# A change to a kernel

A Trainium2 kernel in Tile. Each change is traced through the code before it is run; then its result is given, and at the end why.

## The inputs

From the reference program:

~~~python
D_MODEL = 1024
BATCH = 1
SEQ = 256
DEPTH = 2
D_MIX = D_MODEL
HEAD_DIM = 64
RET_HEADS = 4
RET_WIDTH = RET_HEADS * HEAD_DIM
RET_CHUNK = 128
ROPE_BASE = 10000.0
NSA_HEADS = 8
NSA_KV_HEADS = 2
NSA_GROUP = NSA_HEADS // NSA_KV_HEADS
NSA_WIDTH = NSA_HEADS * HEAD_DIM
NSA_KV_WIDTH = NSA_KV_HEADS * HEAD_DIM
CMP_LEN = 32
CMP_STRIDE = 16
SEL_LEN = 64
N_SELECT = 16
WINDOW = 512
NSA_QBLOCK = 64
N_BRANCH = 3
FORCE_SCORE = 1.0e4
LRU_WIDTH = D_MIX - RET_WIDTH - NSA_WIDTH
LRU_BLOCKS = 4
LRU_BLOCK_DIM = LRU_WIDTH // LRU_BLOCKS
CONV_WIDTH = 4
LRU_C = 8.0
DEEPNORM_ALPHA = (2.0 * DEPTH) ** 0.25
DEEPNORM_BETA = (8.0 * DEPTH) ** -0.25
LN_EPS = 1e-5
IN_SIZES = (RET_WIDTH,) * 4 + (NSA_WIDTH,) + (NSA_KV_WIDTH,) * 6 + (NSA_WIDTH, NSA_HEADS * N_BRANCH, LRU_WIDTH, LRU_WIDTH)
D_IN = sum(IN_SIZES)
IN_SPLIT_POINTS = tuple(int(v) for v in np.cumsum(IN_SIZES)[:-1])
N_MIXERS = 2
DSW_GROUPS = ((128, 1), (512, 4), (2048, 16))
DSW_N_GROUPS = len(DSW_GROUPS)
def setup_inputs(seed=0):
    out = dict(first_inputs(seed))
    for name, value in second_inputs(seed + 1).items():
        if name != "x":
            out[name + "_2"] = value
    return out
def setup_inputs(seed=0):
    import zlib
    import numpy as np
    out = dict(_drawn_inputs(seed))
    spreads = {}
    factors = {'nsa_cmp_pos': 4.6,
     'lru_conv_b': 4.727,
     'lru_b_a': 8.0,
     'lru_b_x': 8.0,
     'norm_mix_2': 6.167,
     'norm_ffn_2': 3.516,
     'a_q_gain_2': 8.0,
     'a_k_gain_2': 8.0,
     'b_q_gain_2': 8.0,
     'b_k_gain_2': 8.0}
    for name, (base, spread) in spreads.items():
        noise = np.random.default_rng([zlib.crc32(name.encode()), seed]).standard_normal(out[name].shape)
        drawn = base * np.exp(spread * noise) if base else spread * noise
        out[name] = __import__('jax').numpy.asarray(drawn.astype(out[name].dtype))
    for name, factor in factors.items():
        out[name] = (out[name] * factor).astype(out[name].dtype)
    return out
~~~

## The kernel

This version passes the check below. Parts that the changes do not touch are left out, as marked.

~~~python
import math
from contextlib import ExitStack
import numpy as np
import concourse.bass as bass
import concourse.tile as tile
from concourse import mybir
F32 = mybir.dt.float32
F32R = mybir.dt.float32r
AF = mybir.ActivationFunctionType
OP = mybir.AluOpType
AX = mybir.AxisListType
S, D, DEPTH, DFF = 256, 1024, 2, 4096
ALPHA = (2.0 * DEPTH) ** 0.25
LN_EPS, RMS_EPS = 1e-5, 1e-6
NEG = -1e30
BIG = 3.0e38
NSA_C0 = 1024
REL_BUCKETS, REL_MAX = 32, 2048
def _pair(c0):
    return np.concatenate([np.r_[c0 + 64 * r:c0 + 64 * r + 64, c0 + 64 * (4 + r):c0 + 64 * (4 + r) + 64]
                           for r in range(4)])
def _chunks():
    r8 = list(range(8))
    halves = (r8[:4], r8[4:])
    ng, nq = _pair(2304), _pair(1024)
    out = {}
    for l in range(DEPTH):
# ... lines 28 to 40 left out
        out["B", l, "ng1"] = ("w_in", l, r8, ng[256:])
        for i, rows in enumerate(((0, 1), (6, 7), (2, 3), (4, 5))):
            out["O", l, i] = ("w_out", l, list(rows), np.r_[0:1024])
    for i in range(DEPTH):
        if i == 0:
            for s in range(4):
                for b, n in enumerate("qkv"):
                    cols = np.concatenate([b * 1536 + g * 512 + s * 128 + np.arange(128) for g in range(3)])
                    for j in (0, 1):
                        out["d" + n, s, j] = ("a_w_qkv_2", 0, halves[j], cols)
            for j in range(2):
                out["do", j] = ("a_w_o_2", 0, [2 * j, 2 * j + 1], np.r_[0:1024])
        else:
            for s in range(4):
                cols = np.r_[256 * s:256 * s + 256]
                for j in (0, 1):
                    out["mqk", s, j] = ("b_w_qkv_2", 0, halves[j], np.r_[cols, 1024 + cols])
                out["mv", s] = ("b_w_qkv_2", 0, r8, 2048 + cols)
            for j in range(4):
                out["mo", j] = ("b_w_o_2", 0, [2 * j, 2 * j + 1], np.r_[0:1024])
        for c in range(16):
            out["f1", i, c] = ("ffn_w1_2", i, r8, np.r_[256 * c:256 * c + 256])
            out["f2", i, c] = ("ffn_w2_2", i, [2 * c, 2 * c + 1], np.r_[0:1024])
    return out
CHUNKS = _chunks()
OFFS, _o = {}, 0
for _k, (_a, _l, _r, _c) in CHUNKS.items():
    OFFS[_k] = (_o, len(_r), len(_c))
    _o += 128 * len(_r) * len(_c)
W_TOTAL = _o
T_COS, T_SIN, T_NSIN = 0, 64, 128
T_DEC, T_MASK, T_CM, T_VT, T_BD = 192, 1216, 1472, 1504, 1552
T_N = 2064
P_POS, P_CW, P_CB, P_BA, P_BX, P_LAM, P_GAIN, P_G = 0, 128, 144, 148, 152, 156, 160, 164
P_N = 196
def _wrow(name, l, r):
    if name == "w_out" and 2 <= r < 6:
        return _pair(256)[(r - 2) * 128:(r - 1) * 128]
    return np.arange(r * 128, r * 128 + 128)
def _pack_weights(inp):
    w = np.empty(W_TOTAL, np.float32)
    for k, (a, l, rows, cols) in CHUNKS.items():
        off, nk, n = OFFS[k]
        m = 64 * nk * n
        for i in range(2):
            r = np.stack([_wrow(a, l, x) for x in rows[i * nk // 2:(i + 1) * nk // 2]], axis=1)
            w[off + i * m:off + i * m + m] = np.asarray(inp[a])[l][r.reshape(-1)][:, cols].reshape(-1)
    return w
def _table():
# ... lines 90 to 98 left out
    for h in range(4):
        g = math.log(1.0 - 2.0 ** (-5.0 - h))
        d = q[None] - p[:, None]
        t[:, T_DEC + 256 * h:T_DEC + 256 * h + 256] = np.where(d >= 0, np.exp(np.maximum(d, 0) * g), 0.0) * 0.125
    t[:, T_MASK:T_MASK + 256] = np.where(128 + p[:, None] >= q[None], 0.0, NEG)
    for i in range(2):
        n = np.arange(16)
        ok = (16 * n[None] + 31 <= (p + 128 * i)[:, None]) & (n[None] < 15)
        t[:, T_CM + 16 * i:T_CM + 16 * i + 16] = np.where(ok, 0.0, NEG)
        v = np.full((128, 8, 3), 0.5, np.float32)
        v[:, :, 0] = np.where(p + 128 * i >= 31, 0.5, 0.0)[:, None]
        t[:, T_VT + 24 * i:T_VT + 24 * i + 24] = v.reshape(128, 24)
    bd = np.zeros((2, 4, 16, 4, 2, 64), np.float32)
    for g in range(2):
        for r in range(4):
            bd[g, r, :, r, g] = 1.0
    t[:, T_BD:T_BD + 512] = bd.reshape(128, 512)
    return np.concatenate([np.eye(128, dtype=np.float32), t], axis=1)
def _bucket(dist):
    n = np.maximum(dist, 0)
    nf = np.maximum(n, 1).astype(np.float32)
    half = REL_BUCKETS // 2
    large = half + (np.log(nf / np.float32(half)) / np.float32(math.log(REL_MAX / half))
                    * np.float32(REL_BUCKETS - half)).astype(np.int32)
    return np.where(n < half, n, np.minimum(large, REL_BUCKETS - 1))
def _onehot():
    o = np.zeros((33, 4, 384), np.float32)
    for m in range(384):
        d = 255 - m
        for g in range(4):
            ok = d >= 0 and (d <= 128 if g == 0 else d % (1, 4, 16, 1)[g] == 0)
            o[int(_bucket(np.array(d))) if ok else 32, g, m] = 1.0
    return o.reshape(33, 4 * 384)
def _pack_params(inp):
    f = {k: np.asarray(v) for k, v in inp.items()}
    p = np.empty((128, P_N), np.float32)
    for l in range(DEPTH):
        for kv in range(2):
            a = f["nsa_cmp_pos"][l, kv].reshape(16, 2, 64).transpose(2, 1, 0).reshape(64, 32)
            c = P_POS + 64 * l + 32 * kv
            p[:64, c:c + 32] = a
            p[64:, c:c + 32] = a
        p[:, P_CW + 8 * l:P_CW + 8 * l + 8] = f["lru_conv_w"][l].reshape(4, 2, 128).transpose(2, 1, 0).reshape(128, 8)
        for c, n in ((P_CB, "lru_conv_b"), (P_BA, "lru_b_a"), (P_BX, "lru_b_x"), (P_LAM, "lru_lambda")):
            p[:, c + 2 * l:c + 2 * l + 2] = f[n][l].reshape(2, 128).T
    for i, n in enumerate(("a_q_gain_2", "a_k_gain_2", "b_q_gain_2", "b_k_gain_2")):
        p[:64, P_GAIN + i] = f[n][0]
        p[64:, P_GAIN + i] = f[n][0]
    for i, (n, l) in enumerate((("norm_mix_2", 0), ("norm_ffn_2", 0), ("norm_mix_2", 1), ("norm_ffn_2", 1))):
        p[:, P_G + 8 * i:P_G + 8 * i + 8] = f[n][l].reshape(8, 128).T
    return p
def _pack(inp):
    f = {k: np.asarray(v) for k, v in inp.items()}
    x = f["x"].reshape(S, D)
    bd = np.zeros((128, DEPTH, 2, 2, 128), np.float32)
    for l in range(DEPTH):
        for i, n in enumerate(("lru_w_a", "lru_w_x")):
            for b in range(4):
                o = 64 * (b % 2)
                bd[o:o + 64, l, i, b // 2, o:o + 64] = f[n][l, b]
    rel = np.full((33, 24), NEG, np.float32)
    rel[:32] = f["rel_bias_2"]
    cw = f["nsa_cmp_w"].reshape(DEPTH, 2, 16, 128, 64).transpose(0, 3, 1, 2, 4).reshape(DEPTH, 128, 2048)
    return {
        "wts": _pack_weights(f),
        "xT": np.ascontiguousarray(x.reshape(S, 8, 128).transpose(2, 1, 0)).reshape(128, 8 * S),
        "xn": x.reshape(2, 128, D),
        "par": _pack_params(f),
        "tab": _table(),
        "onehot": _onehot(),
        "rel": rel,
        "bd": bd.reshape(128, DEPTH * 512),
        "cw": np.ascontiguousarray(cw),
        "lng": f["ln_g"],
# ... lines 173 to 175 left out
    def __init__(self, hs, ls, per, n):
        self.hs, self.ls, self.per, self.n = hs, ls, per, n
    def h(self, k):
        i, j = divmod(k, self.per)
        return self.hs[i][:, j * self.n:(j + 1) * self.n]
    def l(self, k):
        i, j = divmod(k, self.per)
        return self.ls[i][:, j * self.n:(j + 1) * self.n]
BANKS = {"acc": 2, "o": 1, "s": 3, "t": 2}
OUT_TAGS = ("acc", "acc", "o", "t")
EARLY = (0, 1)
TLSIM = True
R_BUFS = 4
W_BUFS = 7
E2_BUFS = 8
Y_BUFS = 4
PR_BUFS = 4
PT_BUFS = 4
LONG_BUFS = 6
def body(ctx, tc, a, out, stop=None):
    nc = tc.nc
    V, A, T, G = nc.vector, nc.scalar, nc.tensor, nc.gpsimd
    wts = a["wts"]
    cst = ctx.enter_context(tc.tile_pool(name="cst", bufs=1))
    wp = ctx.enter_context(tc.tile_pool(name="wp", bufs=3))
    ap_ = ctx.enter_context(tc.tile_pool(name="act", bufs=1))
    sp = ctx.enter_context(tc.tile_pool(name="small", bufs=3))
    ctx1 = ctx.enter_context(ExitStack())
    one = ctx1.enter_context(tc.tile_pool(name="block1", bufs=1))
    ps = ctx.enter_context(tc.tile_pool(name="ps", bufs=4, space=bass.MemoryType.PSUM))
    dr = ctx.enter_context(tc.tile_pool(name="dr", bufs=1, space=bass.MemoryType.DRAM))
    def e2(name="e2"):
        return ap_.tile([128, 512], F32, name=name, tag="e2", bufs=E2_BUFS)
    def bank(tag, name):
        return ps.tile([128, 512], F32, name=name, tag=tag, bufs=BANKS[tag])
    def small(n, name):
        return sp.tile([128, n], F32, name=name, tag=name)
    def load(key):
        off, nk, n = OFFS[key]
        per = nk // 2
        hs, ls = [], []
        for i in range(2):
            raw = wp.tile([128, 1024], F32, name="wr", tag="wr", bufs=R_BUFS)
            r = raw[:, :per * n]
            nc.sync.dma_start(r, bass.AP(tensor=wts.tensor, offset=wts.offset + off + i * 128 * per * n,
                                         ap=[[per * n, 128], [1, per * n]]))
            h = wp.tile([128, 1024], F32R, name="wh", tag="wh", bufs=W_BUFS)
            l = wp.tile([128, 1024], F32R, name="wl", tag="wl", bufs=W_BUFS)
            split(h[:, :per * n], l[:, :per * n], r)
            hs.append(h)
            ls.append(l)
        return Chunk(hs, ls, per, n)
    def mm3(o, sh, sl, mh, ml, start, stop):
        T.matmul(o, sh, mh, start=start, stop=False)
        T.matmul(o, sh, ml, start=False, stop=False)
        T.matmul(o, sl, mh, start=False, stop=stop)
    def new_xT():
        return (ap_.tile([128, 8, S], F32R, name="xh", tag="xh"), ap_.tile([128, 8, S], F32R, name="xl", tag="xl"))
    def split(h, l, src):
        A.activation(h, src, AF.Copy)
        V.tensor_tensor(l, src, h.bitcast(F32), op=OP.subtract)
    xh, xl = new_xT()
    first = []
    for i in range(4):
        x0 = e2("xT0")
        nc.sync.dma_start(x0, a["xT"][:, 512 * i:512 * i + 512])
        split(xh[:, 2 * i:2 * i + 2], xl[:, 2 * i:2 * i + 2], x0.rearrange("p (k s) -> p k s", k=2))
        if i % 2 == 0:
            first.append(load(("A1", 0, i // 2)))
    ident = cst.tile([128, 128], F32, name="ident")
    tab = one.tile([128, T_N], F32, name="tab")
    par = cst.tile([128, P_N], F32, name="par")
    nc.sync.dma_start(ident, a["tab"][:, :128])
    nc.sync.dma_start(tab[:, :T_DEC], a["tab"][:, 128:128 + T_DEC])
    xn = [cst.tile([128, D], F32, name=f"xn{t}") for t in range(2)]
    rel = cst.tile([33, 24], F32, name="rel")
    mask = tab[:, T_MASK:T_MASK + 256]
    nhalf = cst.tile([128, 16], F32, name="nhalf")
    G.memset(nhalf, -0.5)
    bias_d = dr.tile([40, 384], F32, name="bias_d")
    sp4 = cst.tile([128, 4], F32, name="sp4")
    nsp4 = cst.tile([128, 4], F32, name="nsp4")
    hb = cst.tile([128, 8], F32, name="hb")
    gains = cst.tile([128, 2], F32, name="gains")
    def setup():
        nc.sync.dma_start(par, a["par"])
        nc.sync.dma_start(tab[:, T_DEC:], a["tab"][:, 128 + T_DEC:])
        nc.sync.dma_start(rel, a["rel"])
        for t in range(2):
            nc.sync.dma_start(xn[t], a["xn"][t])
        lam = par[:, P_LAM:P_LAM + 4]
        V.tensor_scalar(hb, par[:, P_BA:P_BA + 8], 0.5, None, op0=OP.mult)
        nlam, e, z, z2, s_ = (small(4, n) for n in ("nlam", "lame", "lamz", "lamz2", "lams"))
        V.tensor_scalar(nlam, lam, -1.0, None, op0=OP.mult)
        V.tensor_tensor(e, lam, nlam, op=OP.min)
        A.activation(e, e, AF.Exp)
        V.tensor_scalar(z, e, 2.0, None, op0=OP.add)
        V.reciprocal(z, z)
        V.tensor_tensor(z, z, e, op=OP.mult)
        V.tensor_tensor(z2, z, z, op=OP.mult)
        V.memset(s_, 1.0 / 19)
        for j in range(8, -1, -1):
            V.tensor_tensor(s_, s_, z2, op=OP.mult)
            V.tensor_scalar(s_, s_, 1.0 / (2 * j + 1), None, op0=OP.add)
        V.tensor_tensor(s_, s_, z, op=OP.mult)
        V.tensor_scalar(nlam, nlam, 0.0, 4.0, op0=OP.max, op1=OP.mult)
        V.scalar_tensor_tensor(sp4, s_, 8.0, nlam, op0=OP.mult, op1=OP.add)
        V.tensor_scalar(nsp4, sp4, -1.0, None, op0=OP.mult)
        for i in range(2):
            c = P_GAIN + 2 * i
            V.scalar_tensor_tensor(gains[:, i:i + 1], par[:, c:c + 1], 0.125, par[:, c + 1:c + 2],
                                   op0=OP.mult, op1=OP.mult)
    def biases():
        for g in range(4):
            m = 8 if g < 3 else 16
            c0 = 8 * g if g < 3 else 0
            oh = e2("oh")
            nc.sync.dma_start(oh[:33, :384], a["onehot"][:, g * 384:(g + 1) * 384])
            b_ps = bank("t", "bps")
            T.matmul(b_ps[:m, :384], rel[:, c0:c0 + m], oh[:33, :384], start=True, stop=True)
            b_sb = e2("bsb")
            A.activation(b_sb[:m, :384], b_ps[:m, :384], AF.Copy)
            nc.sync.dma_start(bias_d[8 * g:8 * g + m, :], b_sb[:m, :384])
    def bias_rows(dst, rows):
        for k, (row, n) in enumerate(rows):
            src = bias_d[row:row + 1, :]
            for b in range(4):
                nc.sync.dma_start(dst[32 * b:32 * b + 32, k * n:k * n + n],
                                  bass.AP(tensor=src.tensor, offset=src.offset + 96 - 32 * b,
                                          ap=[[1, 32], [384, n], [1, 256]]))
        V.stream_shuffle(dst, dst, [31 - i for i in range(32)])
    def a_proj(chunks, out_, t):
        ks = [(c, k) for c in chunks for k in range(2 * c.per)]
        q = slice(t * 128, t * 128 + 128)
        for i, (c, k) in enumerate(ks):
            mm3(out_, xh[:, i, q], xl[:, i, q], c.h(k), c.l(k), i == 0, i == len(ks) - 1)
    def b_proj(c, j, o):
        for k in range(8):
            q = slice(j * 128, j * 128 + 128)
            T.matmul(o, c.h(k)[:, q], xh[:, k], start=k == 0, stop=False)
            T.matmul(o, c.h(k)[:, q], xl[:, k], start=False, stop=False)
            T.matmul(o, c.l(k)[:, q], xh[:, k], start=False, stop=k == 7)
    def b_pair(key, name):
        c = load(key)
        o = bank("acc", name)
        for j in range(2):
            b_proj(c, j, o[:, j * 256:(j + 1) * 256])
        return o
    def rpow(o, v, n):
        G.tensor_tensor(o, v, nhalf[:, :n], op=OP.pow)
    def new_y():
        return (ap_.tile([128, 2, S], F32R, name="yh", tag="yh", bufs=Y_BUFS),
                ap_.tile([128, 2, S], F32R, name="yl", tag="yl", bufs=Y_BUFS))
    def accumulators():
        x = [bank(t, "o") for t in OUT_TAGS]
        return [x[:2], x[2:]]
    def o_proj(keys, ys, last=2):
        os_ = accumulators()
        n = len(keys)
        cs = {}
        def part(i, t):
            c = cs[i]
            for k in range(2):
                q = slice(t * 128, t * 128 + 128)
                for hf in range(2):
                    w = slice(hf * 512, hf * 512 + 512)
                    yh, yl = ys[i]
                    mm3(os_[t][hf], yh[:, k, q], yl[:, k, q], c.h(k)[:, w], c.l(k)[:, w],
                        i == 0 and k == 0, i == n - 1 and k == 1)
# ... lines 345 to 354 left out
    def softmax_unit(segs, groups, gate=None):
# ... lines 356 to 358 left out
        pr = pool.tile([128, pcols], F32, name="pr", tag="pr", bufs=PR_BUFS)
        nm, dn = small(8, "anm"), small(4, "adn")
        for i, (q, k, n, m) in enumerate(segs):
            c0 = int(cols[i])
            if c0 % 512 == 0:
                s = bank("s", "as")
            T.matmul(s[:, c0 % 512:c0 % 512 + n], q, k, start=True, stop=True)
            V.tensor_tensor_reduce(pr[:, c0:c0 + n], s[:, c0 % 512:c0 % 512 + n], m, -1.0, BIG, OP.add, OP.min,
                                   nm[:, i:i + 1])
        for i, g in enumerate(groups):
            c = slice(int(cols[g[0]]), int(cols[g[-1] + 1]))
            mi = nm[:, g[0]:g[0] + 1]
            if len(g) > 1:
                mi = nm[:, ns:ns + 1]
                V.tensor_reduce(mi, nm[:, g[0]:g[-1] + 1], axis=AX.X, op=OP.min)
            A.activation(pr[:, c], pr[:, c], AF.Exp, scale=-1.0, bias=mi, accum_out=dn[:, i:i + 1])
        V.reciprocal(dn[:, :ng], dn[:, :ng])
        if gate is not None:
            V.tensor_tensor(dn[:, :ng], dn[:, :ng], gate, op=OP.mult)
        for i, g in enumerate(groups):
            c = slice(int(cols[g[0]]), int(cols[g[-1] + 1]))
            V.tensor_scalar(pr[:, c], pr[:, c], dn[:, i:i + 1], None, op0=OP.mult)
        pt = pool.tile([128, pcols], F32, name="pt", tag="pt", bufs=PT_BUFS)
        for c0 in range(0, w, 512):
            n = min(512, w - c0)
            tp = bank("t", "atp")
            for j in range(0, n, 128):
                T.transpose(tp[:, j:j + 128], pr[:, c0 + j:c0 + j + 128], ident)
            A.activation(pt[:, c0:c0 + n], tp[:, :n], AF.Copy)
        return pt
    pool, pcols = one, 512
    def hybrid(l, lnw, nxt):
        nonlocal xh, xl
        ys = [new_y() for _ in range(4)]
        qkT = ap_.tile([128, 4, S], F32, name="qkT", tag="qT", bufs=4)
        c1 = first if l == 0 else [load(("A1", l, i)) for i in (0, 1)]
        if l == 0:
            setup()
        c3 = [load(("A3", l, i)) for i in (0, 1)]
        o1, o3 = [None] * 2, [None] * 2
        v = ap_.tile([128, 2, 384], F32, name="nv", tag="v", bufs=2)
        gate = []
        for t in range(2):
            o1[t] = bank("acc", "A1o")
            a_proj(c1, o1[t], t)
            o3[t] = bank("acc", "A3o")
            a_proj(c3, o3[t][:, :280], t)
        for t in range(2):
            A.activation(v[:, t, :256], o3[t][:, :256], AF.Copy)
            g = small(24, "gate")
            A.activation(g, o3[t][:, 256:280], AF.Tanh, scale=0.5)
            V.scalar_tensor_tensor(g, g, 1.0, tab[:, T_VT + 24 * t:T_VT + 24 * t + 24], op0=OP.add, op1=OP.mult)
            gate.append(g)
            cos, sin, nsin = (tab[:, c + 32 * t:c + 32 * t + 32] for c in (T_COS, T_SIN, T_NSIN))
            t1, t2 = e2("rot1"), e2("rot2")
            src = o1[t].rearrange("p (h c d) -> p h c d", c=2, d=32)
            V.tensor_tensor(t1.rearrange("p (h d) -> p h d", d=32), o1[t].rearrange("p (h d) -> p h d", d=32),
                            cos[:, None, :].to_broadcast([128, 16, 32]), op=OP.mult)
            t2v = t2.rearrange("p (h c d) -> p h c d", c=2, d=32)
            V.tensor_tensor(t2v[:, :, 0], src[:, :, 1], nsin[:, None, :].to_broadcast([128, 8, 32]), op=OP.mult)
            V.tensor_tensor(t2v[:, :, 1], src[:, :, 0], sin[:, None, :].to_broadcast([128, 8, 32]), op=OP.mult)
            V.tensor_tensor(t1, t1, t2, op=OP.add)
            tp = bank("t", "rtp")
            for j in range(4):
                T.transpose(tp[:, j * 128:(j + 1) * 128], t1[:, j * 128:(j + 1) * 128], ident)
            A.activation(qkT[:, :, t * 128:t * 128 + 128], tp.rearrange("p (j s) -> p j s", j=4), AF.Copy)
        cw = []
        for kv in range(2):
            cw.append(wp.tile([128, 1024], F32, name="wr", tag="wr", bufs=R_BUFS))
            nc.sync.dma_start(cw[kv], a["cw"][l][:, kv * 1024:kv * 1024 + 1024])
        o = b_pair(("B", l, "kvc"), "kvc")
        t2s = []
        for j in range(2):
            t2 = e2("t2")
            pos = par[:, P_POS + 64 * l + 32 * j:P_POS + 64 * l + 32 * j + 32].rearrange("p (b c) -> p b c", b=2)
            for g in range(2):
                ks = o[g * 64:g * 64 + 64, j * 256:(j + 1) * 256]
                for b in range(2):
                    src = bass.AP(tensor=ks.tensor, offset=ks.offset + b, ap=[ks.ap[0], [2, 16], [16, 15]])
                    V.tensor_tensor(t2[b * 64:b * 64 + 64, :480].rearrange("p (c g n) -> p c g n", g=2, n=15)[:, :, g],
                                    src, pos[g * 64:g * 64 + 64, b, :, None].to_broadcast([64, 16, 15]), op=OP.add)
            t2s.append(t2)
        o = b_pair(("B", l, "ksw"), "ksw")
        kT = one.tile([128, 2, S], F32, name="kT", tag="long", bufs=LONG_BUFS)
        A.activation(kT.rearrange("p b s -> p (b s)"), o, AF.Copy)
        qT = ap_.tile([128, 4, S], F32, name="qT", tag="qT", bufs=4)
        for i in range(2):
            o = b_pair(("B", l, f"nq{i}"), "nq")
            A.activation(qT[:, 2 * i:2 * i + 2].rearrange("p j s -> p (j s)"), o, AF.Copy, scale=0.125)
        c2 = [load(("A2", l, i)) for i in (0, 1)]
        rv = ap_.tile([128, 2, 384], F32, name="rv", tag="v", bufs=2)
        rg = one.tile([128, 2, 256], F32, name="rg", tag="long", bufs=LONG_BUFS)
        for t in range(2):
            o = bank("acc", "A2o")
            a_proj(c2, o, t)
            A.activation(rv[:, t, :256], o[:, :256], AF.Copy)
            A.activation(rg[:, t], o[:, 256:], AF.Tanh, scale=0.5)
            V.scalar_tensor_tensor(rg[:, t], rg[:, t], 1.0, o[:, 256:], op0=OP.add, op1=OP.mult)
        yp = bank("o", "yp")
        for h in range(4):
            p, b = h // 2, slice(64 * (h % 2), 64 * (h % 2) + 64)
# ... lines 460 to 471 left out
        st, mv, rs4 = small(48, "rst"), small(16, "rmv"), small(8, "rrs")
# ... lines 473 to 493 left out
        kcb = one.tile([128, 32], F32, name="kcb", tag="kcb", bufs=1)
        vcT = one.tile([64, 128], F32, name="vcT", tag="vcT", bufs=1)
# ... lines 496 to 503 left out
        vcb = one.tile([128, 512], F32, name="vcb", tag="long", bufs=LONG_BUFS)
        V.tensor_tensor(vcb.rearrange("p (e d) -> p e d", d=64), vr[:, None, :64].to_broadcast([128, 8, 64]),
                        tab[:, T_BD:T_BD + 512].rearrange("p (e d) -> p e d", d=64), op=OP.mult)
        pcT = one.tile([128, S], F32, name="pcT", tag="pcT", bufs=1)
        for t in range(2):
# ... lines 509 to 512 left out
            pc = one.tile([128, 8, 16], F32, name="pc", tag="pc", bufs=2)
# ... lines 514 to 518 left out
            V.tensor_reduce(mx, pc, axis=AX.X, op=OP.max)
            V.tensor_tensor(pc, pc, mx[:, :, None].to_broadcast([128, 8, 16]), op=OP.subtract)
            A.activation(pc, pc, AF.Exp)
            V.tensor_reduce(rc, pc, axis=AX.X, op=OP.add)
            V.reciprocal(rc, rc)
            V.tensor_tensor(rc, rc, gate[t].rearrange("p (h b) -> p h b", b=3)[:, :, 0], op=OP.mult)
            V.tensor_tensor(pc, pc, rc[:, :, None].to_broadcast([128, 8, 16]), op=OP.mult)
            pcp = bank("t", "pcp")
            T.transpose(pcp[:, :128], pc.rearrange("p h n -> p (h n)"), ident)
            A.activation(pcT[:, q], pcp[:, :128], AF.Copy)
        att = [one.tile([128, 2, S], F32, name="att", tag="long", bufs=LONG_BUFS) for _ in range(2)]
        for r in range(4):
            for t in range(2):
                n = 128 * (t + 1)
                q = slice(t * 128, t * 128 + 128)
                hs = range(2)
                sg = [[(qT[64 * g:64 * g + 64, r, q], kT[64 * g:64 * g + 64, b, :n], n, mask[:, 256 - n:])
                       for b in range(2)] for g in hs]
                if t == 0:
                    gt = gate[0].rearrange("p (g r b) -> p g r b", g=2, r=4)[:, :, r, 1:]
                    pt = softmax_unit(sg[0] + sg[1], [[0], [1], [2], [3]], gt)
                    pts = [pt[:, :256], pt[:, 256:512]]
                else:
                    pts = [softmax_unit(sg[g], [[0], [1]], gate[1][:, 3 * (4 * g + r) + 1:3 * (4 * g + r) + 3])
                           for g in hs]
                op = bank("o", "nop")
                T.matmul(op[:, :128], vcb[:, r * 128:(r + 1) * 128], pcT[:, q], start=True, stop=False)
                for b in range(2):
                    for j in range(t + 1):
                        for g in hs:
                            c = b * n + j * 128
                            T.matmul(op[64 * g:64 * g + 64, :128], v[:, j, 128 * b + 64 * g:128 * b + 64 * g + 64],
                                     pts[g][:, c:c + 128], start=False, stop=b == 1 and j == t)
                A.activation(att[r // 2][:, r % 2, q], op[:, :128], AF.Copy, scale=0.5)
        bdw = one.tile([128, 512], F32, name="bdw", tag="long", bufs=LONG_BUFS)
        nc.sync.dma_start(bdw, a["bd"][:, l * 512:l * 512 + 512])
        o = b_pair(("B", l, "lx"), "lx")
        lxp = one.tile([128, 2, 260], F32, name="lxp", tag="lxp", bufs=1)
        G.memset(lxp[:, :, :4], 0.0)
        A.activation(lxp[:, :, 4:], o.rearrange("p (j s) -> p j s", j=2), AF.Copy)
        xc = e2("xc")
        la, lt, li = e2("la"), e2("lt"), e2("li")
        for j in range(2):
            q = slice(j * 256, j * 256 + 256)
            w = P_CW + 8 * l + 4 * j
            V.tensor_scalar(xc[:, q], lxp[:, j, 4:260], par[:, w + 3:w + 4], par[:, P_CB + 2 * l + j:P_CB + 2 * l + j + 1],
                            op0=OP.mult, op1=OP.add)
            for k in (2, 1, 0):
                V.scalar_tensor_tensor(xc[:, q], lxp[:, j, 1 + k:257 + k], par[:, w + k:w + k + 1], xc[:, q],
                                       op0=OP.mult, op1=OP.add)
            gp = bank("t", "lgp")
            for i in range(2):
                b0 = i * 256 + j * 128
                T.matmul(gp[:, i * 256:(i + 1) * 256], bdw[:, b0:b0 + 128], xc[:, q], start=True, stop=True)
            cj = 2 * l + j
            th = e2("lth")
            A.activation(th[:, :256], gp[:, :256], AF.Tanh, scale=0.5, bias=hb[:, cj:cj + 1])
            A.activation(li[:, q], gp[:, 256:], AF.Tanh, scale=0.5, bias=hb[:, 4 + cj:5 + cj])
            A.activation(la[:, q], th[:, :256], AF.Exp, scale=nsp4[:, cj:cj + 1], bias=nsp4[:, cj:cj + 1])
            A.activation(lt[:, q], th[:, :256], AF.Tanh, scale=sp4[:, cj:cj + 1], bias=sp4[:, cj:cj + 1])
        a2 = e2("a2")
        V.tensor_tensor(a2, la, la, op=OP.mult)
        V.scalar_tensor_tensor(lt, a2, 1.0, lt, op0=OP.add, op1=OP.mult)
        A.activation(lt, lt, AF.Sqrt, scale=0.25)
        V.scalar_tensor_tensor(li, li, 1.0, xc, op0=OP.add, op1=OP.mult)
        V.tensor_tensor(li, li, lt, op=OP.mult)
        for j in range(2):
            q = slice(j * 256, j * 256 + 256)
            V.tensor_tensor_scan(lt[:, q], la[:, q], li[:, q], 0.0, op0=OP.mult, op1=OP.add)
        def silu2(o, name):
            th = e2(name)
            A.activation(th, o, AF.Tanh, scale=0.5)
            V.scalar_tensor_tensor(th, th, 1.0, o, op0=OP.add, op1=OP.mult)
            return th
        def flat(x):
            return x.rearrange("p k s -> p (k s)")
        th = silu2(b_pair(("B", l, "lg"), "lg"), "lgt")
        V.scalar_tensor_tensor(th, lt, 0.5, th, op0=OP.mult, op1=OP.mult)
        split(flat(ys[1][0]), flat(ys[1][1]), th)
        for i in range(2):
            th = silu2(b_pair(("B", l, f"ng{i}"), "ng"), "ngt")
            V.tensor_tensor(th, th, flat(att[i]), op=OP.mult)
            split(flat(ys[2 + i][0]), flat(ys[2 + i][1]), th)
        os_ = o_proj([("O", l, i) for i in range(4)], ys)
        gb = one.tile([128, 2048], F32, name="lngb", tag="big", bufs=1)
        for i, nme in enumerate(("lng", "lnb")):
            src = a[nme][l]
            nc.sync.dma_start(gb[:, i * 1024:(i + 1) * 1024],
                              bass.AP(tensor=src.tensor, offset=src.offset, ap=[[0, 128], [1, D]]))
        if l == 0:
            biases()
        xT = new_xT()
        for t in range(2):
            st, mv, rs = small(12, "lst"), small(2, "lmv"), small(1, "lrs")
            for hf in range(2):
                q = slice(hf * 512, hf * 512 + 512)
                V.scalar_tensor_tensor(xn[t][:, q], xn[t][:, q], ALPHA, os_[t][hf], op0=OP.mult, op1=OP.add)
                V.bn_stats(st[:, 6 * hf:6 * hf + 6], xn[t][:, q])
            V.bn_aggr(mv, st)
            V.tensor_scalar(rs, mv[:, 1:2], LN_EPS, None, op0=OP.add)
            rpow(rs, rs, 1)
            for hf in range(2):
                q = slice(hf * 512, hf * 512 + 512)
                V.scalar_tensor_tensor(xn[t][:, q], xn[t][:, q], mv[:, 0:1], gb[:, q], op0=OP.subtract, op1=OP.mult)
                V.scalar_tensor_tensor(xn[t][:, q], xn[t][:, q], rs, gb[:, 1024 + hf * 512:1024 + hf * 512 + 512],
                                       op0=OP.mult, op1=OP.add)
                transposed(xT, t, hf, nxt)
        xh, xl = xT
    def transposed(xT, t, hf, gi):
        tp = bank("s", "xtp")
        for j in range(4):
            c = hf * 512 + j * 128
            T.transpose(tp[:, j * 128:j * 128 + 128], xn[t][:, c:c + 128], ident)
        h, l = (x[:, 4 * hf:4 * hf + 4, t * 128:t * 128 + 128] for x in xT)
        tv = tp.rearrange("p (j s) -> p j s", j=4)
        if gi is None:
            split(h, l, tv)
            return
        g = [par[:, P_G + 8 * gi + 4 * hf + j:P_G + 8 * gi + 4 * hf + j + 1] for j in range(4)]
        for j in range(4):
            A.activation(h[:, j], tv[:, j], AF.Copy, scale=g[j])
        for j in range(4):
            V.scalar_tensor_tensor(l[:, j], tv[:, j], g[j], h[:, j].bitcast(F32), op0=OP.mult, op1=OP.subtract)
    def rms(name):
        out_ = []
        for t in range(2):
            sq, ss, r = e2("sq"), small(2, name + "s"), small(1, name)
            for hf in range(2):
                A.activation(sq, xn[t][:, hf * 512:hf * 512 + 512], AF.Square, accum_out=ss[:, hf:hf + 1])
            V.tensor_tensor(r, ss[:, 0:1], ss[:, 1:2], op=OP.add)
            V.tensor_scalar(r, r, 1.0 / D, RMS_EPS, op0=OP.mult, op1=OP.add)
            rpow(r, r, 1)
            out_.append(r)
        return out_
    def head_norm(src, n, r, r2, name):
        ms, sq, o = small(n, name + "ms"), e2("qsq"), e2("qn")
        by = "p (h d) -> p h d"
        A.activation(o[:, :n * 64], src, AF.Copy)
        src = o[:, :n * 64]
        A.activation(sq[:, :n * 64], src, AF.Square)
        V.tensor_reduce(ms, sq[:, :n * 64].rearrange(by, d=64), axis=AX.X, op=OP.add)
        V.tensor_scalar(ms, ms, r2, RMS_EPS, op0=OP.mult, op1=OP.add)
        rpow(ms, ms, n)
        V.tensor_scalar(ms, ms, r, None, op0=OP.mult)
# ... lines 663 to 665 left out
    def squares(r, name):
        out_ = []
        for t in range(2):
            r2 = small(1, name)
            V.tensor_scalar(r2, r[t], r[t], 1.0 / 64, op0=OP.mult, op1=OP.mult)
            out_.append(r2)
        return out_
    def values(pairs, yh, yl):
        op = bank("o", "aop")
        n = len(pairs[0])
        for i in range(n):
            for hd in range(2):
                T.matmul(op[64 * hd:64 * hd + 64, :128], pairs[hd][i][0], pairs[hd][i][1], start=i == 0, stop=i == n - 1)
        split(yh, yl, op[:, :128])
    def residual(os_, scale, gi):
        nonlocal xh, xl
        xT = new_xT() if gi is not None else None
        for t in range(2):
            for hf in range(2):
                q = slice(hf * 512, hf * 512 + 512)
                if scale is None:
                    V.tensor_tensor(xn[t][:, q], xn[t][:, q], os_[t][hf], op=OP.add)
                else:
                    V.scalar_tensor_tensor(xn[t][:, q], os_[t][hf], scale[t], xn[t][:, q], op0=OP.mult, op1=OP.add)
                if gi is not None:
                    transposed(xT, t, hf, gi)
                else:
                    nc.sync.dma_start(out[t * 128:t * 128 + 128, q], xn[t][:, q])
        if gi is not None:
            xh, xl = xT
    def dsw(r):
        r2 = squares(r, "r2")
        ys = [new_y() for _ in range(2)]
        for s in range(4):
            bias = pool.tile([128, 6, 256], F32, name="bias", tag="bias", bufs=2)
            bias_rows(bias, [(8 * g + 2 * s, 2) for g in range(3)])
            qT = ap_.tile([128, 4, S], F32, name="dqT", tag="qT", bufs=4)
            kT = ap_.tile([128, 4, S], F32, name="dkT", tag="qT", bufs=4)
            v = ap_.tile([128, 2, 384], F32, name="dv", tag="v", bufs=2)
            for n, dst, gain in (("q", qT, gains[:, 0:1]), ("k", kT, 1.0)):
                cs = [load(("d" + n, s, j)) for j in (0, 1)]
                for t in range(2):
                    o = bank("acc", "d" + n)[:, :384]
                    a_proj(cs, o, t)
                    x = head_norm(o, 6, r[t], r2[t], "d")
                    tp = bank("t", "dtp")
                    for j in range(3):
                        T.transpose(tp[:, j * 128:j * 128 + 128], x[:, j * 128:j * 128 + 128], ident)
                    A.activation(dst[:, :3, t * 128:t * 128 + 128], tp[:, :384].rearrange("p (j s) -> p j s", j=3),
                                 AF.Copy, scale=gain)
            cs = [load(("dv", s, j)) for j in (0, 1)]
            for t in range(2):
                o = bank("acc", "dv")[:, :384]
                a_proj(cs, o, t)
                A.activation(v[:, t], o, AF.Copy, scale=r[t])
            yh, yl = ys[s // 2]
            for t in range(2):
                n = 128 * (t + 1)
                q = slice(t * 128, t * 128 + 128)
                pairs = []
                for hd in range(2):
                    b = slice(64 * hd, 64 * hd + 64)
                    pt = softmax_unit([(qT[b, g, q], kT[b, g, :n], n, bias[:, 2 * g + hd, 256 - n:])
                                       for g in range(3)], [[0, 1, 2]])
                    pairs.append([(v[:, j, 128 * g + 64 * hd:128 * g + 64 * hd + 64],
                                   pt[:, g * n + j * 128:g * n + j * 128 + 128])
                                  for g in range(3) for j in range(t + 1)])
                values(pairs, yh[:, s % 2, q], yl[:, s % 2, q])
        return o_proj([("do", j) for j in range(2)], ys)
    def moba(r):
        r2 = squares(r, "r2")
        ys = [new_y() for _ in range(4)]
        for s in range(4):
            bias = pool.tile([128, 4, 256], F32, name="mbias", tag="bias", bufs=2)
            bias_rows(bias, [(24 + 4 * s, 4)])
            qT = ap_.tile([128, 4, S], F32, name="mqT", tag="qT", bufs=4)
            v = ap_.tile([128, 2, 384], F32, name="mv", tag="v", bufs=2)
# ... lines 743 to 771 left out
    def ffn(i, gi):
        os_ = accumulators()
        hid, w2 = {}, {}
        def up(c):
            w = load(("f1", i, c))
            yh, yl = hid[c] = new_y()
            o = bank("s", "f1")
            for j in range(2):
                b_proj(w, j, o[:, j * 256:j * 256 + 256])
            z = e2("fz")
            A.activation(z, o, AF.Relu)
            V.tensor_tensor(z, z, z, op=OP.mult)
            split(yh.rearrange("p k s -> p (k s)"), yl.rearrange("p k s -> p (k s)"), z)
        def up_early(cs):
            ws = [load(("f1", i, c)) for c in cs]
            for c in cs:
                hid[c] = new_y()
            for t in range(2):
                q = slice(t * 128, t * 128 + 128)
                for c, w in zip(cs, ws):
                    o = bank("s", "f1")
                    a_proj([w], o[:, :256], t)
                    z = e2("fz")
                    A.activation(z[:, :256], o[:, :256], AF.Relu)
                    V.tensor_tensor(z[:, :256], z[:, :256], z[:, :256], op=OP.mult)
                    tp = bank("t", "ftp")
                    for j in range(2):
                        T.transpose(tp[:, j * 128:j * 128 + 128], z[:, j * 128:j * 128 + 128], ident)
                    split(hid[c][0][:, :, q], hid[c][1][:, :, q], tp[:, :256].rearrange("p (j s) -> p j s", j=2))
        def down(c, t):
            yh, yl = hid[c]
            w = w2[c]
            for k in range(2):
                q = slice(t * 128, t * 128 + 128)
                for hf in range(2):
                    x = slice(hf * 512, hf * 512 + 512)
                    mm3(os_[t][hf], yh[:, k, q], yl[:, k, q], w.h(k)[:, x], w.l(k)[:, x],
                        c == 0 and k == 0, c == 15 and k == 1)
        up_early(EARLY)
        r = rms("r")
        for c in range(16):
            if len(EARLY) <= c + 1 < 16:
                up(c + 1)
            w2[c] = load(("f2", i, c))
            if c < 14:
                down(c, 0)
                down(c, 1)
        for t in range(2):
            for c in (14, 15):
                down(c, t)
        r2 = []
        for t in range(2):
            q = small(1, "fr2")
            V.tensor_tensor(q, r[t], r[t], op=OP.mult)
            r2.append(q)
        residual(os_, r2, gi)
    def dump():
        for t in range(2):
            nc.sync.dma_start(out[t * 128:t * 128 + 128, :], xn[t])
    hybrid(0, None, None)
    if stop == 1:
        return dump()
    hybrid(1, None, 0)
    if stop == 2:
        return dump()
    ctx1.close()
    pool, pcols = ctx.enter_context(tc.tile_pool(name="block2", bufs=1, reuse_waits="tile")), 768
    r = rms("r")
    os_ = dsw(r)
    if stop == 3:
        return residual(os_, None, None)
    residual(os_, None, 1)
    ffn(0, 2 if stop != 4 else None)
    if stop == 4:
        return
    os_ = moba(rms("r"))
    if stop == 5:
        return residual(os_, None, None)
    residual(os_, None, 3)
    ffn(1, None)
def build(arrays, stop=None):
    import concourse.bacc as bacc
    nc = bacc.Bacc("TRN2", target_bir_lowering=False, num_devices=1)
    aps = {n: nc.dram_tensor("in_" + n, x.shape, mybir.dt.from_np(x.dtype), kind="ExternalInput").ap()
           for n, x in arrays.items()}
    out = nc.dram_tensor("out_0", (S, D), F32, kind="ExternalOutput").ap()
    with tile.TileContext(nc, schedule_with_timeline_sim=TLSIM) as tc:
        with ExitStack() as ctx:
            body(ctx, tc, aps, out, stop)
    return nc
def kernel(**inputs):
    from concourse.bass_utils import run_bass_kernel_spmd
    arrays = _pack(inputs)
    nc = build(arrays)
    r = run_bass_kernel_spmd(nc, [{"in_" + n: x for n, x in arrays.items()}], core_ids=[0])
    return r.results[0]["out_0"].reshape(1, S, D)
~~~

## The check

Each version is built for the chip and then run in the instruction-level simulator with its race detector on. The run must end, and the outputs must be finite and agree with the reference within bounds. A version can fail by a data race, a semaphore race, a deadlock, NaN or inf, wrong values, a read of memory that it has not written, or a refusal by the build. The simulator fills memory that was never written with NaN and refuses most reads of bytes that still belong to an earlier tile. Tile gives a tile its slot at its first write; tiles of one tag take their slots in the order in which the code first writes them, while other ready work may be reordered; a deadlock over slots is found when the kernel is built.

## Change 1, to the kernel above

~~~diff
--- before.py
+++ after.py
@@ -69,10 +69,10 @@
     _o += 128 * len(_r) * len(_c)
 W_TOTAL = _o
 T_COS, T_SIN, T_NSIN = 0, 64, 128
-T_DEC, T_MASK, T_CM, T_VT, T_BD = 192, 1216, 1472, 1504, 1552
+T_VT, T_CM, T_DEC, T_MASK, T_BD = 192, 240, 272, 1296, 1552
 T_N = 2064
-P_POS, P_CW, P_CB, P_BA, P_BX, P_LAM, P_GAIN, P_G = 0, 128, 144, 148, 152, 156, 160, 164
-P_N = 196
+P_POS, P_CW, P_CB, P_BA, P_BX, P_LAM, P_GAIN, P_G, P_LNG, P_LNB = 0, 128, 144, 148, 152, 156, 160, 164, 196, 212
+P_N = 228
 def _wrow(name, l, r):
     if name == "w_out" and 2 <= r < 6:
         return _pair(256)[(r - 2) * 128:(r - 1) * 128]
@@ -139,6 +139,8 @@
             p[:64, c:c + 32] = a
             p[64:, c:c + 32] = a
         p[:, P_CW + 8 * l:P_CW + 8 * l + 8] = f["lru_conv_w"][l].reshape(4, 2, 128).transpose(2, 1, 0).reshape(128, 8)
+        for c, n in ((P_LNG, "ln_g"), (P_LNB, "ln_b")):
+            p[:, c + 8 * l:c + 8 * l + 8] = f[n][l].reshape(8, 128).T
         for c, n in ((P_CB, "lru_conv_b"), (P_BA, "lru_b_a"), (P_BX, "lru_b_x"), (P_LAM, "lru_lambda")):
             p[:, c + 2 * l:c + 2 * l + 2] = f[n][l].reshape(2, 128).T
     for i, n in enumerate(("a_q_gain_2", "a_k_gain_2", "b_q_gain_2", "b_k_gain_2")):
@@ -257,12 +259,12 @@
     nsp4 = cst.tile([128, 4], F32, name="nsp4")
     hb = cst.tile([128, 8], F32, name="hb")
     gains = cst.tile([128, 2], F32, name="gains")
+    lnp = cst.tile([128, 16], F32, name="lnp")
     def setup():
         nc.sync.dma_start(par, a["par"])
         nc.sync.dma_start(tab[:, T_DEC:], a["tab"][:, 128 + T_DEC:])
-        nc.sync.dma_start(rel, a["rel"])
-        for t in range(2):
-            nc.sync.dma_start(xn[t], a["xn"][t])
+        for c, d in ((P_LNG, lnp[:, 0:8]), (P_LNB, lnp[:, 8:16])):
+            V.tensor_tensor(d, par[:, c + 8:c + 16], par[:, P_G:P_G + 8], op=OP.mult)
         lam = par[:, P_LAM:P_LAM + 4]
         V.tensor_scalar(hb, par[:, P_BA:P_BA + 8], 0.5, None, op0=OP.mult)
         nlam, e, z, z2, s_ = (small(4, n) for n in ("nlam", "lame", "lamz", "lamz2", "lams"))
@@ -286,6 +288,7 @@
             V.scalar_tensor_tensor(gains[:, i:i + 1], par[:, c:c + 1], 0.125, par[:, c + 1:c + 2],
                                    op0=OP.mult, op1=OP.mult)
     def biases():
+        nc.sync.dma_start(rel, a["rel"])
         for g in range(4):
             m = 8 if g < 3 else 16
             c0 = 8 * g if g < 3 else 0
@@ -387,13 +390,11 @@
             A.activation(pt[:, c0:c0 + n], tp[:, :n], AF.Copy)
         return pt
     pool, pcols = one, 512
-    def hybrid(l, lnw, nxt):
+    def hybrid(l, nxt, before):
         nonlocal xh, xl
         ys = [new_y() for _ in range(4)]
         qkT = ap_.tile([128, 4, S], F32, name="qkT", tag="qT", bufs=4)
         c1 = first if l == 0 else [load(("A1", l, i)) for i in (0, 1)]
-        if l == 0:
-            setup()
         c3 = [load(("A3", l, i)) for i in (0, 1)]
         o1, o3 = [None] * 2, [None] * 2
         v = ap_.tile([128, 2, 384], F32, name="nv", tag="v", bufs=2)
@@ -422,6 +423,8 @@
             for j in range(4):
                 T.transpose(tp[:, j * 128:(j + 1) * 128], t1[:, j * 128:(j + 1) * 128], ident)
             A.activation(qkT[:, :, t * 128:t * 128 + 128], tp.rearrange("p (j s) -> p j s", j=4), AF.Copy)
+        if l == 0:
+            setup()
         cw = []
         for kv in range(2):
             cw.append(wp.tile([128, 1024], F32, name="wr", tag="wr", bufs=R_BUFS))
@@ -550,6 +553,7 @@
                             T.matmul(op[64 * g:64 * g + 64, :128], v[:, j, 128 * b + 64 * g:128 * b + 64 * g + 64],
                                      pts[g][:, c:c + 128], start=False, stop=b == 1 and j == t)
                 A.activation(att[r // 2][:, r % 2, q], op[:, :128], AF.Copy, scale=0.5)
+        before()
         bdw = one.tile([128, 512], F32, name="bdw", tag="long", bufs=LONG_BUFS)
         nc.sync.dma_start(bdw, a["bd"][:, l * 512:l * 512 + 512])
         o = b_pair(("B", l, "lx"), "lx")
@@ -608,22 +612,42 @@
         if l == 0:
             biases()
         xT = new_xT()
-        for t in range(2):
-            st, mv, rs = small(12, "lst"), small(2, "lmv"), small(1, "lrs")
-            for hf in range(2):
-                q = slice(hf * 512, hf * 512 + 512)
-                V.scalar_tensor_tensor(xn[t][:, q], xn[t][:, q], ALPHA, os_[t][hf], op0=OP.mult, op1=OP.add)
-                V.bn_stats(st[:, 6 * hf:6 * hf + 6], xn[t][:, q])
-            V.bn_aggr(mv, st)
-            V.tensor_scalar(rs, mv[:, 1:2], LN_EPS, None, op0=OP.add)
+        if nxt is None:
+            pg, pb = par[:, P_LNG + 8 * l:P_LNG + 8 * l + 8], par[:, P_LNB + 8 * l:P_LNB + 8 * l + 8]
+        else:
+            pg, pb = lnp[:, 0:8], lnp[:, 8:16]
+        for t in range(2):
+            sm, sq, nm, rs, nr = small(2, "lsm"), small(2, "lsq"), small(1, "lnm"), small(1, "lrs"), small(1, "lnr")
+            halves = [slice(hf * 512, hf * 512 + 512) for hf in range(2)]
+            for hf, q in enumerate(halves):
+                V.scalar_tensor_tensor(xn[t][:, q], xn[t][:, q], ALPHA, os_[t][hf], op0=OP.mult, op1=OP.add,
+                                       accum_out=sm[:, hf:hf + 1])
+            V.tensor_scalar(nm, sm[:, 0:1], sm[:, 1:2], -1.0 / D, op0=OP.add, op1=OP.mult)
+            for hf, q in enumerate(halves):
+                A.activation(e2("lnq"), xn[t][:, q], AF.Square, bias=nm, accum_out=sq[:, hf:hf + 1])
+            V.tensor_scalar(rs, sq[:, 0:1], sq[:, 1:2], 1.0 / D, op0=OP.add, op1=OP.mult)
+            V.tensor_scalar(rs, rs, LN_EPS, None, op0=OP.add)
             rpow(rs, rs, 1)
-            for hf in range(2):
-                q = slice(hf * 512, hf * 512 + 512)
-                V.scalar_tensor_tensor(xn[t][:, q], xn[t][:, q], mv[:, 0:1], gb[:, q], op0=OP.subtract, op1=OP.mult)
-                V.scalar_tensor_tensor(xn[t][:, q], xn[t][:, q], rs, gb[:, 1024 + hf * 512:1024 + hf * 512 + 512],
-                                       op0=OP.mult, op1=OP.add)
-                transposed(xT, t, hf, nxt)
+            V.tensor_scalar(nr, nm, rs, None, op0=OP.mult)
+            for hf, q in enumerate(halves):
+                A.activation(xn[t][:, q], xn[t][:, q], AF.Identity, scale=rs, bias=nr)
+                tp = bank("s", "xtp")
+                u = e2("lnu")
+                for j in range(4):
+                    k = 4 * hf + j
+                    T.transpose(tp[:, j * 128:j * 128 + 128], xn[t][:, k * 128:k * 128 + 128], ident)
+                    V.tensor_scalar(u[:, j * 128:j * 128 + 128], tp[:, j * 128:j * 128 + 128], pg[:, k:k + 1],
+                                    pb[:, k:k + 1], op0=OP.mult, op1=OP.add)
+                h, lo = (x[:, 4 * hf:4 * hf + 4, t * 128:t * 128 + 128] for x in xT)
+                split(h, lo, u.rearrange("p (j s) -> p j s", j=4))
+        def finish():
+            for t in range(2):
+                for hf in range(2):
+                    q = slice(hf * 512, hf * 512 + 512)
+                    V.tensor_tensor(xn[t][:, q], xn[t][:, q], gb[:, q], op=OP.mult)
+                    V.tensor_tensor(xn[t][:, q], xn[t][:, q], gb[:, 1024 + hf * 512:1536 + hf * 512], op=OP.add)
         xh, xl = xT
+        return finish
     def transposed(xT, t, hf, gi):
         tp = bank("s", "xtp")
         for j in range(4):
@@ -631,9 +655,6 @@
             T.transpose(tp[:, j * 128:j * 128 + 128], xn[t][:, c:c + 128], ident)
         h, l = (x[:, 4 * hf:4 * hf + 4, t * 128:t * 128 + 128] for x in xT)
         tv = tp.rearrange("p (j s) -> p j s", j=4)
-        if gi is None:
-            split(h, l, tv)
-            return
         g = [par[:, P_G + 8 * gi + 4 * hf + j:P_G + 8 * gi + 4 * hf + j + 1] for j in range(4)]
         for j in range(4):
             A.activation(h[:, j], tv[:, j], AF.Copy, scale=g[j])
@@ -801,9 +822,9 @@
         def down(c, t):
             yh, yl = hid[c]
             w = w2[c]
-            for k in range(2):
-                q = slice(t * 128, t * 128 + 128)
-                for hf in range(2):
+            q = slice(t * 128, t * 128 + 128)
+            for hf in range(2):
+                for k in range(2):
                     x = slice(hf * 512, hf * 512 + 512)
                     mm3(os_[t][hf], yh[:, k, q], yl[:, k, q], w.h(k)[:, x], w.l(k)[:, x],
                         c == 0 and k == 0, c == 15 and k == 1)
@@ -828,16 +849,20 @@
     def dump():
         for t in range(2):
             nc.sync.dma_start(out[t * 128:t * 128 + 128, :], xn[t])
-    hybrid(0, None, None)
+    def load_x():
+        for t in range(2):
+            nc.sync.dma_start(xn[t], a["xn"][t])
+    finish = hybrid(0, None, load_x)
     if stop == 1:
+        finish()
         return dump()
-    hybrid(1, None, 0)
+    finish = hybrid(1, 0, finish)
+    finish()
     if stop == 2:
         return dump()
     ctx1.close()
     pool, pcols = ctx.enter_context(tc.tile_pool(name="block2", bufs=1, reuse_waits="tile")), 768
-    r = rms("r")
-    os_ = dsw(r)
+    os_ = dsw(rms("r"))
     if stop == 3:
         return residual(os_, None, None)
     residual(os_, None, 1)
~~~

### Trace

1. Hunks in order.
   - Table: T_VT, T_CM, T_DEC, T_MASK move; T_BD and T_N stay. `P_LNG`, `P_LNB` extend `par` to 228 columns.
   - `_pack_params` fills the new columns.
   - A `lnp` [128,16] tile is added. `setup` builds it and loses the `rel` and `xn` loads.
   - `biases` loads `rel`.
   - `hybrid` takes `before`. `setup()` moves after the rotation loop, and `before()` sits ahead of `bdw`.
   - Layer norm is rewritten: `accum_out` sums, Square with bias, Identity, transposes, per-feature scale and bias on transposed data. `finish` applies `gb` to `xn` later.
   - `transposed` loses its `gi is None` branch.
   - `down` swaps its k and hf loops.
   - The tail calls `load_x`, `finish` and `rms`.

2. Does the new table layout overlap? VT takes 48 columns from 192 to 240, CM 32 to 272, DEC 1024 to 1296, MASK 256 to 1552, BD 512 to 2064. The areas abut and end at T_N. The left-out part of `_table` fills other columns (cos and sin at 0 to 192, which are unmoved).

3. `setup()` now follows the gate and rotation code; what does that code read? It reads cos/sin/nsin below 192 and `tab[:, T_VT + 24 * t:...]`, at most column 240. The early load `tab[:, :T_DEC]` now covers 0..271, so the bytes are written by the first DMA. `par` is first read at `pos`, after `setup()`. DEC, MASK and BD are read later still. All readers come after their writers in trace order, so Tile gives the waits.

4. `par` columns: P_G is 164 with 4*8 columns, ending 196. LNG takes 196..211 and LNB 212..227, two layers of 8 each, total 228. `f[n][l].reshape(8, 128).T` puts feature 128k+p at partition p, column k. `lnp` multiplies `par[:, c + 8:c + 16]` (layer 1) by `par[:, P_G:P_G + 8]`, norm_mix_2 layer 0. This matches `hybrid(1, 0, ...)`. Both inputs are SBUF at partition 0.

5. `rel`: its only printed reader is the matmul in `biases`, after the new DMA. `xn`: `load_x` runs as `before()` in layer 0, ahead of the first printed read, the ALPHA update. Nothing in the printed part of `hybrid` reads it sooner.

6. Layer-norm arithmetic, t=0. `scalar_tensor_tensor` writes ALPHA*xn+o and, with `accum_out=sm[:, hf:hf + 1]`, a per-half sum. The second input is the single PSUM tensor, so the one-PSUM-input limit holds. Is the accumulation an add? op1 is `OP.add`, so either reading (fixed sum, or reduction by op1) gives a sum; whether the builder takes this argument on this instruction is not printed. The Trainium skill treats a VectorE accumulator output as a separate accumulator read; Tile orders its reader.
   Then nm = (s0+s1)*(-1/1024), the negative mean. Square with `bias=nm` gives (x-mean)^2, whose sums give the variance after 1/D. EPS is added and `rpow` raises to -0.5. nr = nm*rs, and Identity gives rs*x - mean*rs. This is the normalized value.

7. ScalarE operands: bias and scale are [128,1] SBUF fp32, and the Trainium skill describes the affine as func(scale*in+bias). The in-place Identity has the same extents. `e2("lnq")` is written and never read, which leaves its slot free once written.

8. PSUM: one `xtp` bank in tag "s" gets four transposes at columns 0, 128, 256, 384, with a VectorE read after each. Can transpose j+1 collide with the read of slice j? It is one tile, and Tile's bank tracker serializes a TensorE write against a VectorE access in the same bank. Does transpose j+1 spoil earlier data? The Trainium skill says that a first matmul clears bits only, leaving data outside its output. Slice j is therefore intact, and nothing accumulates there.
   `tensor_scalar` takes two [P,1] fp32 scalars, the same dtype as required; output `u` is SBUF.

9. The result of `split`: `u` as [128,4,128] goes to h/lo for 4hf..4hf+3 and t's 128 columns. k runs 0..3 for hf=0 and 4..7 for hf=1, so `pg[:, k]` is the right feature group. For l=0, u = z*g+b. For l=1, u = z*(g*G)+b*G = (z*g+b)*G, equal to the previous `transposed` with gain G. The row rms factor enters later through `r`, computed on finished `xn`.

10. `finish` for layer 0 runs as `before()` inside layer 1. The closure keeps layer 0's `gb`, `q` is local, and `xn` holds z until then. Does layer 1 read `xn` earlier? The first printed read is its ALPHA update, after `before()`. The value there is z*g+b, as before. The slices 0..511, 512..1023 and 1024..1535, 1536..2047 of `gb` are correct.

11. The `gb` lifetime is longer, and tag "big" has one buffer. The second `lngb` is written after `o_proj` in layer 1, later than `finish`'s reads, and those reads need nothing from the second `gb`. So no cycle appears among the printed uses. If a left-out line of `hybrid` (460-471, 473-493, 496-503, 509-512, 514-518) also used "big", its write would stand ahead of `finish` and could block if `finish`'s reads depended on it. The printed lines show no such user, so this remains an open point, not a fault.

12. The second `finish()` precedes `ctx1.close()`, so `gb` and its pool are live. Its `xn` writes follow the transposes that read z; Tile tracks that write-after-read. `rms` comes after it, so `dsw(rms("r"))` sees final values.

13. Slots: per t the e2 order is lnq, lnq, lnu, lnu, all short-lived against 8 buffers. `biases` tiles precede them and release after their DMA. The "s" tag has 3 buffers, one per half, freed by the last `tensor_scalar`. `os_` banks are read by the ALPHA updates and freed. The moved `setup` uses its own small tags with no shared slot. Could `cw` holding two of four "wr" slots matter? Those lines do not change.

14. Space: growth is 128 B for `par`, 64 B for `lnp`, and the small tags replace `lst`/`lmv` (168 B over three buffers) by `lsm`, `lsq`, `lnm`, `lnr` (72 B before padding). Printed block-1 pools sum to: wp 73,728; act 71,680; cst about 9,912; block1 about 49,888; together 205,208 B against about 212,800. Small tags visible add about 2 KiB; left-out tiles are unknown. The growth is of the order of a hundred bytes, far below the visible slack.

15. `down`: for each hf bank, k=0 comes first and k=1 last, start at c=0,k=0 and stop at c=15,k=1. Per-bank order is unchanged. The removed `gi is None` branch: `residual` calls `transposed` only with `gi` not None, and `hybrid` no longer calls it.

16. Weighing: no printed fault remains. The riskiest access is `finish` reading layer 0's `gb` deep into layer 1; the sole printed rewrite of "big" follows `before()`. Residual doubts are an unseen "big" user and the builder's handling of `accum_out` on `scalar_tensor_tensor`. The forecast is a pass.

Verdict before the run: it passes the check (chance of passing: 82 in 100).

### Result

The version passed the check.

## Why change 1 passed

A near version read memory that it had not written, or went out of bounds:

~~~text
RuntimeError: Attempt to read data for sbuf tensor tab_118 (id: 25) accessed memory that's uninitialized
~~~

From that version to this one:

~~~diff
--- before.py
+++ after.py
@@ -70,5 +70,5 @@
 W_TOTAL = _o
 T_COS, T_SIN, T_NSIN = 0, 64, 128
-T_DEC, T_MASK, T_CM, T_VT, T_BD = 192, 1216, 1472, 1504, 1552
+T_VT, T_CM, T_DEC, T_MASK, T_BD = 192, 240, 272, 1296, 1552
 T_N = 2064
 P_POS, P_CW, P_CB, P_BA, P_BX, P_LAM, P_GAIN, P_G, P_LNG, P_LNB = 0, 128, 144, 148, 152, 156, 160, 164, 196, 212
~~~

The moved `setup()` is where this could most easily have broken. It now follows the loop that reads `tab[:, T_VT + 24 * t:T_VT + 24 * t + 24]`, and `setup()` issues the second table load, `nc.sync.dma_start(tab[:, T_DEC:], ...)`. Ahead of that loop only `nc.sync.dma_start(tab[:, :T_DEC], ...)` has written `tab`.

The line that keeps it right is `T_VT, T_CM, T_DEC, T_MASK, T_BD = 192, 240, 272, 1296, 1552`. The early load fills columns 0 to 271, and the gate reads columns 192 to 239.

The near version differs only in that line. There `T_DEC` is 192 and `T_VT` is 1504, so the early load stops at column 191, while the gate reads 1504 to 1551 before the later load stands in the code. Its message names `tab_118` as read while uninitialized, which fits that read. It prints no columns or instruction, but the gate's read is the only one standing ahead of the second load that uses `tab` outside the columns already filled: the cosine and sine reads stay below 192. The kernel before the change used the old layout safely because `setup()` ran before the loop.

The deciding rule, that a read must follow a write of the same bytes, comes from the check and the message. Tile orders a read after writes earlier in the code and cannot supply a write that comes later.

The trace in hindsight. The forecast was right. Step 3 decided it: it matched the gate's columns, the last of which is 239, against the early load of 0..271, which is exactly what the near version lacks. One detail of step 3 is false: `par` is first read inside `setup()` itself, after its load, and not at `pos`; the order it concludes still holds. The space sum recounts: 73,728 + 71,680 + 9,912 + 49,888 = 205,208 B.

Steps 5, 10 and 11 rested partly on left-out lines of `hybrid`, and step 6 left open whether the builder takes `accum_out` on `scalar_tensor_tensor`. The pass settles that the build accepts it, that no unseen user of tag "big" deadlocks, that space suffices, and that the values agree in the simulator. It settles nothing about the chip (not run).

To carry over. When a partial load of a table is moved past readers, compare every column those readers use with the columns loaded before them, using the new offset constants.
